# A change to a kernel

A Trainium2 kernel in Tile. Each change is traced through the code before it is run; then its result is given, and at the end why.

## The inputs

From the reference program:

~~~python
D_MODEL = 1024
BATCH = 1
SEQ = 512
DEPTH = 2
RET_HEAD_DIM = 128
RET_WIDTH = D_MODEL // 2
RET_HEADS = RET_WIDTH // RET_HEAD_DIM
HGRN_HEAD_DIM = 128
HGRN_WIDTH = D_MODEL - RET_WIDTH
HGRN_HEADS = HGRN_WIDTH // HGRN_HEAD_DIM
MIX_WIDTH = RET_WIDTH + HGRN_WIDTH
IN_WIDTHS = [RET_WIDTH] * 4 + [HGRN_WIDTH] * 5
IN_COLS = sum(IN_WIDTHS)
RET_CHUNK = 128
HGRN_CHUNK = 64
ROPE_BASE = 10000.0
N_EXPERTS = 16
CAPACITY_FACTOR = 2
EXPERT_FF = 1024
NORM_EPS = 1e-6
kernel_name = "hymba_style_retention_hgrn2_expert_choice_encoder"
_drawn_inputs = setup_inputs
def setup_inputs(seed: int = 0) -> dict:
    key = jax.random.key(seed)
    ks = jax.random.split(key, 14)
    f32 = jnp.float32
    x = jax.random.normal(ks[0], (BATCH, SEQ, D_MODEL), f32)
    norm1_g = 1.0 + 0.02 * jax.random.normal(ks[1], (DEPTH, D_MODEL), f32)
    w_in = jax.random.normal(ks[2], (DEPTH, D_MODEL, IN_COLS), f32) * D_MODEL ** -0.5
    ret_norm_g = 1.0 + 0.02 * jax.random.normal(ks[3], (DEPTH, RET_WIDTH), f32)
    hgrn_norm_g = 1.0 + 0.02 * jax.random.normal(ks[4], (DEPTH, HGRN_WIDTH), f32)
    w_out = jax.random.normal(ks[5], (DEPTH, MIX_WIDTH, D_MODEL), f32) * MIX_WIDTH ** -0.5
    lower_bounds = 0.1 * jax.random.normal(ks[6], (DEPTH, HGRN_WIDTH), f32)
    norm2_g = 1.0 + 0.02 * jax.random.normal(ks[7], (DEPTH, D_MODEL), f32)
    w_router = jax.random.normal(ks[8], (DEPTH, D_MODEL, N_EXPERTS), f32) * D_MODEL ** -0.5
    w_gate = jax.random.normal(ks[9], (DEPTH, N_EXPERTS, D_MODEL, EXPERT_FF), f32) * D_MODEL ** -0.5
    w_up = jax.random.normal(ks[10], (DEPTH, N_EXPERTS, D_MODEL, EXPERT_FF), f32) * D_MODEL ** -0.5
    w_down = jax.random.normal(ks[11], (DEPTH, N_EXPERTS, EXPERT_FF, D_MODEL), f32) * EXPERT_FF ** -0.5
    final_norm_g = 1.0 + 0.02 * jax.random.normal(ks[12], (D_MODEL,), f32)
    return {"x": x, "norm1_g": norm1_g, "w_in": w_in, "ret_norm_g": ret_norm_g,
            "hgrn_norm_g": hgrn_norm_g, "w_out": w_out, "lower_bounds": lower_bounds,
            "norm2_g": norm2_g, "w_router": w_router, "w_gate": w_gate, "w_up": w_up,
            "w_down": w_down, "final_norm_g": final_norm_g}
def setup_inputs(seed=0):
    import zlib
    import numpy as np
    out = dict(_drawn_inputs(seed))
    spreads = {}
    factors = {'ret_norm_g': 8.966,
     'hgrn_norm_g': 8.664,
     'lower_bounds': 7.022,
     'final_norm_g': 8.324,
     'norm2_g': 4.857}
    for name, (base, spread) in spreads.items():
        noise = np.random.default_rng([zlib.crc32(name.encode()), seed]).standard_normal(out[name].shape)
        drawn = base * np.exp(spread * noise) if base else spread * noise
        out[name] = __import__('jax').numpy.asarray(drawn.astype(out[name].dtype))
    for name, factor in factors.items():
        out[name] = (out[name] * factor).astype(out[name].dtype)
    return out
~~~

## The kernel

This version passes the check below. Parts that the changes do not touch are left out, as marked.

~~~python
from collections import deque
from contextlib import ExitStack
import numpy as np
import concourse.bass as bass
import concourse.tile as tile
from concourse import mybir
F32 = mybir.dt.float32
F32R = mybir.dt.float32r
BF = mybir.dt.bfloat16
U8 = mybir.dt.uint8
AF = mybir.ActivationFunctionType
OP = mybir.AluOpType
P = 128
S = 512
D = 1024
NT = S // P
ND = D // P
NH = 4
DEPTH = 2
NE = 16
CAP = 64
EPS = 1e-6
LEVELS = (1, 2, 4, 8, 16, 32, 64)
N_SLOTS = 21
PIECES = ((0, 512), (512, 256), (768, 256))
# ... lines 26 to 39 left out
    scale = P ** -0.5
# ... lines 41 to 55 left out
class Kernel:
    def __init__(self, ctx, tc, a, out, depth=DEPTH, dump=None):
        self.tc, self.nc, self.a, self.out = tc, tc.nc, a, out
        self.depth, self.dump = depth, dump or {}
        pool = lambda name, bufs, **k: ctx.enter_context(tc.tile_pool(name=name, bufs=bufs, **k))
# ... lines 61 to 73 left out
    def slot(self, shape, dt=F32):
        if not self.free:
            raise MemoryError(f"no slot: {[t.name for _, t in self.owner.values()]} {list(self.loaded)}")
        i = self.free.popleft()
        self.n += 1
        t = self.sp.tile([P] + list(shape), dt, tag=f"s{i}", name=f"s{i}_{self.n}")
        self.owner[id(t)] = (i, t)
        return t
    def put(self, *tiles):
        for t in tiles:
            i, _ = self.owner.pop(id(t))
            self.free.append(i)
    def tmp2(self, dt=F32, shape=(512,)):
        self.n += 1
        return self.t2.tile([P] + list(shape), dt, tag="t2", name=f"t2_{self.n}")
    def tmp4(self, shape=(1024,), dt=F32):
        self.n += 1
        return self.t4.tile([P] + list(shape), dt, tag="t4", name=f"t4_{self.n}")
    def small(self, shape, dt=F32, tag=None, bufs=None):
        self.n += 1
        tag = tag or "sm" + "x".join(map(str, shape))
        return self.sm.tile([P] + list(shape), dt, tag=tag, name=f"sm_{self.n}", bufs=bufs)
    def pj(self):
        self.n += 1
        return self.ps.tile([P, 512], F32, tag="pj", name=f"pj_{self.n}", bufs=4)
    def pb(self):
        self.n += 1
        return self.ps.tile([P, 512], F32, tag="pb", name=f"pb_{self.n}", bufs=4)
    def plan(self):
        a = self.a
        for l in range(self.depth):
            for g in self.GROUPS:
                for j in range(2):
                    self.wq.append((("in", l, g, j), a["w_in"][l, j * 512:(j + 1) * 512, g * 512:(g + 1) * 512]
# ... lines 108 to 112 left out
            for q in range(NE // 2):
# ... lines 114 to 118 left out
                if q < NE // 2 - 1:
                    for j in range(4):
                        for e in (2 * q, 2 * q + 1):
                            self.wq.append((("w_down", l, e, j), a["w_down"][l, e, j * 256:(j + 1) * 256, :]
                                            .rearrange("(k p) c -> p k c", p=P), [2, 1024]))
                else:
                    for i, (lo, n) in enumerate(PIECES):
                        m = 1024 // n
                        for j in range(ND // m):
                            self.wq.append((("w_down", l, i, j),
                                            [a["w_down"][l, e, j * m * P:(j + 1) * m * P, lo:lo + n]
                                             .rearrange("(k p) c -> p k c", p=P) for e in (2 * q, 2 * q + 1)],
                                            [2, m, n]))
    def pump(self, reserve=0, until=None, ahead=99, kinds=None):
        while self.wq and (kinds is None or self.wq[0][0][0] in kinds or until is not None) and ((len(self.free) > reserve and len(self.loaded) < ahead
                              and self.early() < self.EARLY) or until is not None):
            key, src, shape = self.wq.popleft()
            t = self.slot(shape)
            for i, part in enumerate(src if isinstance(src, list) else [src]):
                self.nc.sync.dma_start(t[:, i] if isinstance(src, list) else t, part)
            self.loaded[key] = t
            if key == until:
                return
    def early(self):
        return sum(1 for k in self.loaded if k[1] > self.layer)
    def take(self, key):
        if key not in self.loaded:
            self.pump(until=key)
        return self.loaded.pop(key)
    def consts(self):
        nc, a, cp = self.nc, self.a, self.cp
        self.rows = self.tmp2(shape=(P,))[:16]
        nc.sync.dma_start(self.rows, a["norm1_g"].rearrange("l (h p) -> (l h) p", p=P))
        self.ident = cp.tile([P, P], F32, name="ident")
        nc.sync.dma_start(self.ident, a["ident"])
        self.eps = cp.tile([P, 1], F32, name="eps")
        nc.vector.memset(self.eps, EPS)
        self.root()
        self.pick = cp.tile([P, 2, 32], F32, name="pick")
# ... lines 158 to 160 left out
    def norm_gain(self):
        nc = self.nc
        pt = self.pb()
        nc.tensor.transpose(pt[:, :16], self.rows, self.ident[:16, :16])
        self.cols1 = self.cp.tile([P, 16], F32, name="cols1")
        nc.vector.tensor_copy(self.cols1, pt[:, :16])
    def more_consts(self):
        nc, a, cp = self.nc, self.a, self.cp
        q = nc.gpsimd
        rows = self.tmp2(shape=(P,))[:40]
        r = 0
        for nm in ("ret_norm_g", "hgrn_norm_g", "lower_bounds", "norm2_g"):
            n = 16 if nm == "norm2_g" else 8
            q.dma_start(rows[r:r + n], a[nm].rearrange("l (h p) -> (l h) p", p=P))
            r += n
        pt = self.pb()
        nc.tensor.transpose(pt[:, :40], rows, self.ident[:40, :40])
        self.cols = cp.tile([P, 40], F32, name="cols")
        nc.vector.tensor_copy(self.cols, pt[:, :40])
        self.lmask = cp.tile([P, len(LEVELS), P], U8, name="lmask")
        lm = self.tmp4([len(LEVELS), P])
        q.dma_start(lm, a["lmask"])
        nc.gpsimd.tensor_copy(self.lmask, lm)
        for nm, shape in (("slots", [CAP]), ("slotcol", [1]), ("fold", [NE]), ("dec_k", [NH, 2])):
            t = cp.tile([P] + shape, F32, name=nm)
            setattr(self, nm, t)
            q.dma_start(t, a[nm])
        u = self.tmp2(shape=(P,))
        q.dma_start(u, a["upto"])
        self.upto, self.all = cp.tile([P, P], BF, name="upto"), cp.tile([P, P], BF, name="all")
        nc.gpsimd.tensor_copy(self.upto, u)
        nc.gpsimd.memset(self.all, 1.0)
        self.lower_bound()
    def lower_bound(self):
        nc, cp = self.nc, self.cp
        lb = cp.tile([P, 8, 4], F32, name="lbwork")
        l0, l1 = self.cols[:, 16:20], self.cols[:, 20:24]
        v = nc.vector
        v.tensor_tensor(lb[:, 0], l0, l1, op=OP.max)
        v.tensor_tensor(lb[:, 1], l0, lb[:, 0], op=OP.subtract)
        v.tensor_tensor(lb[:, 2], l1, lb[:, 0], op=OP.subtract)
        nc.scalar.activation(lb[:, 1:3], lb[:, 1:3], AF.Exp)
        v.tensor_tensor(lb[:, 3], lb[:, 1], lb[:, 2], op=OP.add)
# ... lines 204 to 206 left out
        v.tensor_tensor(lb[:, 5], lb[:, 1], lb[:, 2], op=OP.add)
        v.tensor_tensor(lb[:, 6], lb[:, 5], lb[:, 1], op=OP.subtract)
        v.tensor_scalar(lb[:, 7], lb[:, 6], -1.0, 1.0, op0=OP.mult, op1=OP.add)
        self.lb, self.omlb = lb[:, 6], lb[:, 7]
    def view(self, t, off, dims):
        return bass.AP(tensor=t.tensor, offset=t.offset + off, ap=[list(t.ap[0])] + [list(d) for d in dims])
    def squares(self, tt, part, lo, n, engine):
        nc = self.nc
        hv, s = self.h[tt // 2][:, tt % 2, lo:lo + n], self.ss[:, part, tt:tt + 1]
        junk = self.tmp2(BF)[:, :n]
        if engine is nc.scalar:
            nc.scalar.activation(junk, hv, AF.Square, accum_out=s)
        else:
            nc.vector.scalar_tensor_tensor(junk, hv, 1.0, hv, op0=OP.mult, op1=OP.mult, accum_out=s)
    def new_squares(self):
        self.ss = self.small([3, NT], tag="ss", bufs=2)
    def root(self):
        self.nc.scalar.activation(self.small([1], tag="root", bufs=1), self.eps, AF.Sqrt)
    def rstd(self, a, b, out=None):
        nc, v = self.nc, self.nc.vector
        w = self.small([4, NT], tag="rstd")[:, :, a:b]
        out = w[:, 3] if out is None else out
        v.scalar_tensor_tensor(w[:, 0], self.ss[:, 0, a:b], D * EPS, self.ss[:, 1, a:b], op0=OP.add, op1=OP.add)
        nc.scalar.activation(w[:, 1], w[:, 0], AF.Sqrt, scale=1.0 / D)
        v.reciprocal(w[:, 1], w[:, 1])
        v.tensor_tensor(w[:, 2], w[:, 1], w[:, 1], op=OP.mult)
        v.scalar_tensor_tensor(w[:, 2], w[:, 2], -0.5 / D, w[:, 0], op0=OP.mult, op1=OP.mult)
        v.scalar_tensor_tensor(out, w[:, 2], 1.5, w[:, 1], op0=OP.add, op1=OP.mult)
        return out
    def load_h(self, src):
        self.h = [self.slot([2, D]) for _ in range(2)]
        for tt in range(NT):
            self.nc.sync.dma_start(self.h[tt // 2][:, tt % 2], src[:, tt])
    def begin(self, l):
        self.mix_layer, self.nsplit, self.parts, self.wo = l, 0, {}, {}
        self.mH, self.mL = [None] * 2, [None] * 2
        self.xg = [self.slot([4, S]) for _ in range(2)]
    def turn_in(self, ks, banks):
        for tt in range(NT):
            for k, pt in zip(ks, banks):
                self.nc.tensor.transpose(pt[:, tt * P:(tt + 1) * P], self.h[tt // 2][:, tt % 2, k * P:(k + 1) * P],
                                         self.ident)
    def gain_in(self, ks, banks, engines):
        nc = self.nc
        for k, pt, e in zip(ks, banks, engines):
            x, g = self.xg[k // 4][:, k % 4], self.cols1[:, 8 * self.mix_layer + k:8 * self.mix_layer + k + 1]
            if e is nc.scalar:
                e.activation(x, pt, AF.Copy, scale=g)
            else:
                e.tensor_scalar(x, pt, g, None, op0=OP.mult)
    def norm1(self, l):
        nc, v = self.nc, self.nc.vector
        if l == 0:
            self.begin(0)
            self.new_squares()
            for tt in range(NT):
                self.squares(tt, 0, 0, 512, nc.scalar)
                self.squares(tt, 1, 512, 512, v)
            self.norm_gain()
            banks = [self.pb() for _ in range(4)] + [self.pj() for _ in range(4)]
            self.turn_in(range(ND), banks)
        r = self.rstd(0, NT)
        if l == 0:
            self.gain_in((0, 1, 2, 4, 3, 5, 6, 7), [banks[k] for k in (0, 1, 2, 4, 3, 5, 6, 7)],
                         (nc.scalar, v, nc.scalar, v, nc.scalar, v, nc.scalar, v))
        else:
            for tt in range(NT):
                nc.sync.dma_start(self.hd[:, tt], self.h[tt // 2][:, tt % 2])
        self.put(*self.h)
        pr = self.pb()
        for tt in range(NT):
            nc.tensor.matmul(pr[:, tt * P:(tt + 1) * P], lhsT=r[:, tt:tt + 1].to_broadcast([P, P]), rhs=self.ident,
                             start=True, stop=True)
        self.xH = [self.slot([4, S], F32R) for _ in range(2)]
        self.xL = [self.slot([4, S], F32R) for _ in range(2)]
        for k in range(ND):
            H, L = self.xH[k // 4][:, k % 4], self.xL[k // 4][:, k % 4]
            x = self.xg[k // 4][:, k % 4]
            v.tensor_tensor(x, x, pr, op=OP.mult)
            nc.scalar.activation(H, x, AF.Copy)
            (nc.gpsimd if k % 2 else v).tensor_tensor(L, x, H, op=OP.subtract)
            if k in (1, 3):
                self.split(k // 2)
        self.put(*self.xg)
    WAIT, RATE = 4, 0.7
    EARLY = 5
    BUDGET = (1.0, 1.0, 1.0, 1.0, 2.2, 1.2)
    GROUPS = (4, 5, 6, 7, 0, 1, 2, 3, 8)
    def split(self, upto):
        nc = self.nc
        while self.nsplit <= min(upto, 4 * len(self.GROUPS) - 1):
            i = self.nsplit
            self.nsplit += 1
            g, j, jj = self.GROUPS[i // 4], i % 4 // 2, i % 2
            if jj == 0:
                self.raw = self.take(("in", self.mix_layer, g, j))
            part = self.slot([2, 2, 512], F32R)
            wh, low = part[:, 0], part[:, 1]
            src = self.raw[:, 2 * jj:2 * jj + 2]
            nc.scalar.activation(wh, src, AF.Copy)
            e = nc.gpsimd if self.GROUPS[i // 4] in (7, 2) and i % 2 else nc.vector
            e.tensor_tensor(low, src, wh, op=OP.subtract)
            self.parts[i] = part
            if jj:
                self.put(self.raw)
    def proj(self, n, natural, evacuate):
        nc = self.nc
        pg = [self.pj() for _ in range(4)]
        for q in range(4):
            self.split(4 * n + q + 1)
            part = self.parts.pop(4 * n + q)
            wh, low = part[:, 0], part[:, 1]
            for c in range(4):
                cs = slice(c * P, (c + 1) * P)
                for k2 in range(2):
                    k = 2 * q + k2
                    H, L = wh[:, k2], low[:, k2]
                    xh, xl = self.xH[k // 4][:, k % 4], self.xL[k // 4][:, k % 4]
                    if natural:
                        ops = ((xh[:, cs], H), (xh[:, cs], L), (xl[:, cs], H))
                    else:
                        ops = ((H[:, cs], xh), (H[:, cs], xl), (L[:, cs], xh))
                    for i, (lhsT, rhs) in enumerate(ops):
                        nc.tensor.matmul(pg[c], lhsT=lhsT, rhs=rhs, start=(k == 0 and i == 0),
                                         stop=(k == ND - 1 and i == 2))
                if q == 3:
                    evacuate(c, pg[c])
                if c == 3:
                    self.put(part)
                yield
    def forget(self, l, d, c, ps):
        nc = self.nc
        F, K = self.F[c // 2][:, c % 2, d], self.K[c // 2][:, c % 2, d]
        nc.scalar.activation(F, ps, AF.Sigmoid)
        nc.scalar.activation(K, ps, AF.Sigmoid, scale=-1.0)
        if l > 0:
            lb, om = self.lb[:, c:c + 1], self.omlb[:, c:c + 1]
            nc.vector.tensor_scalar(F, F, om, lb, op0=OP.mult, op1=OP.add)
            nc.vector.tensor_scalar(K, K, om, None, op0=OP.mult)
    def silu_q(self, c, ps):
        nc = self.nc
        if c == 0:
            self.q = self.slot([NH, S])
        sg = self.tmp2()
        nc.scalar.activation(sg, ps, AF.Sigmoid)
        nc.vector.scalar_tensor_tensor(self.q[:, c], ps, P ** -0.5, sg, op0=OP.mult, op1=OP.mult)
    def copy_out(self, name, c, ps):
        if c == 0:
            setattr(self, name, self.slot([NT, 512]))
        self.nc.scalar.activation(getattr(self, name)[:, c], ps, AF.Copy)
    def gate_out(self, name, row, c, ps):
        nc = self.nc
        if c == 0:
            setattr(self, name, self.slot([NH, S]))
        sg = self.tmp2()
        nc.scalar.activation(sg, ps, AF.Sigmoid)
        nc.vector.scalar_tensor_tensor(getattr(self, name)[:, c], ps, self.cols[:, row + c:row + c + 1], sg,
                                       op0=OP.mult, op1=OP.mult)
    def rotate(self, name, c, ps):
        nc = self.nc
        if c == 0:
            setattr(self, name, self.slot([NH, S]))
        dst = getattr(self, name)[:, c]
        sw = self.tmp2()
        nc.scalar.activation(sw[0:64], ps[64:128], AF.Copy)
        nc.scalar.activation(sw[64:128], ps[0:64], AF.Copy)
        nc.vector.tensor_tensor(dst, ps, self.rope[:, 0], op=OP.mult)
        nc.gpsimd.tensor_tensor(sw, sw, self.rope[:, 1], op=OP.mult)
        nc.vector.tensor_tensor(dst, dst, sw, op=OP.add)
    def level_keys(self, kt, k0, m):
        kv = kt.rearrange("p (j two i) -> p j two i", two=2, i=m)
        for e in range(2):
            src = k0[:, 1 - e].rearrange("p (j two i) -> p j two i", two=2, i=m)[:, :, e]
            self.nc.scalar.activation(kv[:, :, e], src, AF.Copy)
        return kt
    def hgrn_pair(self, hp):
        nc, v = self.nc, self.nc.vector
        heads = (2 * hp, 2 * hp + 1)
        F, K = self.F[hp], self.K[hp]
        Q = self.slot([2, 2, S])
        AT, T, Tn, kd, kt, B = {}, {}, {}, {}, {}, {}
        for c in heads:
            hh = c % 2
            B[c] = self.slot([4, S])
            kd[c], AT[c], Tn[c] = B[c][:, 0], B[c][:, 2].rearrange("p (b t) -> p b t", b=NT), B[c][:, 3]
            v.tensor_tensor(kd[c], K[:, hh, 0], K[:, hh, 1], op=OP.add)
            v.tensor_tensor(Q[:, hh], F[:, hh], self.q[:, None, c].to_broadcast([P, 2, S]), op=OP.mult)
            kt[c] = self.level_keys(B[c][:, 1], K[:, hh], 1)
            T[c] = (F[:, hh], S)
            yield 1.75
        for c in heads:
            sc = self.pb().rearrange("p (b t) -> p b t", b=NT)
            for b in range(NT):
                bs = slice(b * P, (b + 1) * P)
                nc.tensor.matmul(sc[:, b], lhsT=kd[c][:, bs], rhs=self.q[:, c, bs], start=True, stop=True)
            v.tensor_tensor(AT[c], sc, self.ident[:, None, :].to_broadcast([P, NT, P]), op=OP.mult)
            yield 0.65
        for n, m in enumerate(LEVELS):
            J = S // (2 * m)
            for c in heads:
                hh = c % 2
                q0, k0 = Q[:, hh], K[:, hh]
                sc = self.pb().rearrange("p (b t) -> p b t", b=NT)
                for b in range(NT):
                    qv = self.view(q0, b * P, [[2 * m, P // (2 * m)], [S + m, 2], [1, m]])
# ... lines 412 to 423 left out
                n2 = S // (2 * m)
                dst, ds = (Tn[c], n2) if n % 2 == 0 else (F[:, hh], S)
                te = bass.AP(tensor=t.tensor, offset=to, ap=[list(t.ap[0]), [ts, 2], [2, J]])
                td = bass.AP(tensor=t.tensor, offset=to + 1, ap=[list(t.ap[0]), [ts, 2], [2, J]])
                dv = bass.AP(tensor=dst.tensor, offset=dst.offset, ap=[list(dst.ap[0]), [ds, 2], [1, J]])
                nc.gpsimd.tensor_tensor(dv, te, td, op=OP.mult)
                T[c] = (dst, ds)
                yield 1.9
        W = {}
        for c in heads:
            part = lambda x: x[:, :3 * P].rearrange("p (b t) -> p b t", b=3)
            W[c] = [part(B[c][:, 0]), part(B[c][:, 1]), part(F[:, c % 2, 0]), part(F[:, c % 2, 1])]
        for c in heads:
            hh = c % 2
            for d in range(2):
                pk = self.pb().rearrange("p (b t) -> p b t", b=NT)
                for i in range(3):
                    b = i + 1 - d
                    nc.tensor.transpose(pk[:, i], K[:, hh, d, b * P:(b + 1) * P], self.ident)
                nc.scalar.activation(W[c][d], pk[:, :3], AF.Copy)
            yield 0.4
        for c in heads:
            t, ts = T[c]
            self.states(W[c], self.v2, c, lambda d, b: t[:, d * ts + b:d * ts + b + 1])
            yield 1.0
        for c in heads:
            hh = c % 2
            if self.oh is None:
                self.oh = self.slot([NH, S])
            po = self.tile_outputs(W[c], self.v2, c, AT[c], Q[:, hh, 0, :3 * P], Q[:, hh, 1, P:])
            yield 0.5
            nc.scalar.activation(self.oh[:, c], po, AF.Copy)
            self.put(B[c])
        self.put(F, K, Q)
    def states(self, W, val, c, decay):
        nc, v = self.nc, self.nc.vector
        for d in (1, 0):
            pu = self.pb().rearrange("p (b t) -> p b t", b=NT)
            for i in range(3):
                b = i + 1 - d
                nc.tensor.matmul(pu[:, i], lhsT=W[d][:, i], rhs=val[:, b, c * P:(c + 1) * P], start=True, stop=True)
            st = W[2 + d]
            order = (0, 1, 2) if d else (2, 1, 0)
            nc.scalar.activation(st[:, order[0]], pu[:, order[0]], AF.Copy)
            for i0, i in zip(order, order[1:]):
                b = i + 1 - d
                v.scalar_tensor_tensor(st[:, i], st[:, i0], decay(d, b), pu[:, i], op0=OP.mult, op1=OP.add)
    def tile_outputs(self, W, val, c, AT, qb, qf):
        nc = self.nc
        po = self.pb()
        for b in range(NT):
            ops = [(val[:, b, c * P:(c + 1) * P], AT[:, b])]
            if b > 0:
                ops.append((W[3][:, b - 1], qf[:, (b - 1) * P:b * P]))
            if b < NT - 1:
                ops.append((W[2][:, b], qb[:, b * P:(b + 1) * P]))
            for i, (lhsT, rhs) in enumerate(ops):
                nc.tensor.matmul(po[:, b * P:(b + 1) * P], lhsT=lhsT, rhs=rhs, start=(i == 0), stop=(i == len(ops) - 1))
        return po
    def hgrn(self):
        for hp in range(2):
            yield from self.hgrn_pair(hp)
        self.put(self.q, self.v2)
    def head_rstd(self):
        nc = self.nc
        pn = self.pb()
        for c in range(NH):
            nc.tensor.matmul(pn[32 * c:32 * c + 32], lhsT=self.pick[:, 0], rhs=self.rsq[c], start=True, stop=c > 0)
        nc.tensor.matmul(pn[:32], lhsT=self.pick[:, 1], rhs=self.hsq, start=False, stop=True)
        self.rr = self.tmp2()
        nc.scalar.activation(self.rr, pn, AF.Sqrt, scale=1.0 / P, bias=self.eps)
        yield 1.0
        nc.vector.reciprocal(self.rr, self.rr)
        yield 3.3
    def row(self, r):
        pt = self.pb()
        g = 32 * (r // 32)
        self.nc.tensor.matmul(pt, lhsT=self.view(self.ident[g:g + 32], r, [[0, P]]), rhs=self.rr[g:g + 32], start=True,
                              stop=True)
        return pt
    def retention(self):
# ... lines 505 to 510 left out
        W, X, AT = {}, {}, {}
        def keys(c):
            sc, pk = self.pb().rearrange("p (b t) -> p b t", b=NT), self.pb().rearrange("p (b t) -> p b t", b=NT)
            X[c] = self.slot([4, 3, P])
            W[c], AT[c] = [X[c][:, i] for i in range(4)], self.tmp2(shape=(NT, P))
            for b in range(NT):
                bs = slice(b * P, (b + 1) * P)
                nc.tensor.transpose(pk[:, b], self.rk[:, c, bs], self.ident)
                nc.tensor.matmul(sc[:, b], lhsT=self.rk[:, c, bs], rhs=self.rq[:, c, bs], start=True, stop=True)
            for d in range(2):
                nc.scalar.activation(W[c][d], pk[:, 1 - d:4 - d], AF.Copy, scale=self.dec_k[:, c, 1 - d:2 - d])
            nc.vector.tensor_tensor(AT[c], sc, dec_in[:, c, None].to_broadcast([P, NT, P]), op=OP.mult)
        def states(c):
            g = float((1.0 - 2.0 ** (-5.0 - c)) ** P)
            self.states(W[c], self.rv, c, lambda d, b: g)
            q = self.rq[:, c].rearrange("p (b t) -> p b t", b=NT)
            for d in range(2):
                nc.gpsimd.tensor_tensor(W[c][d], q[:, d:d + 3], dec_q[:, c, 1 - d, None].to_broadcast([P, 3, P]),
                                        op=OP.mult)
        def out(c):
            zb, zf = (W[c][d].rearrange("p b t -> p (b t)") for d in range(2))
            po = self.tile_outputs(W[c], self.rv, c, AT[c], zb, zf)
            nc.scalar.activation(self.ro[:, c], po, AF.Copy)
            self.rsq[c] = AT[c].rearrange("p b t -> p (b t)")
            nc.scalar.activation(self.rsq[c], po, AF.Square)
            self.put(X[c])
# ... lines 537 to 568 left out
    def mix_out(self, row, c, ps):
# ... lines 570 to 577 left out
        for i in (c - 1, c) if c == NH - 1 else (c - 1,):
            if i >= 0:
                H, L = self.mH[1][:, i], self.mL[1][:, i]
# ... lines 581 to 595 left out
    def lead(self, gen, side=None, budget=0.0):
        credit = 0.0
        for _ in gen:
            self.pump(0, ahead=2, kinds=("in", "out"))
            credit += budget
            while side is not None and credit > 0.0:
                cost = next(side, None)
                if cost is None:
                    break
                credit -= cost
    def mixer(self, l):
# ... lines 607 to 618 left out
        self.hsq = self.t2.tile([P, S], F32, name=f"hsq{l}", tag="tn", bufs=1)
        hg = self.hgrn()
        B = self.BUDGET
# ... lines 622 to 625 left out
        for _ in hg:
            pass
        wo = self.wout_split(l)
        def eighth():
            yield from self.retention()
            for _ in range(4):
                yield next(wo)
        side = eighth()
        self.lead(self.proj(7, False, lambda c, ps: self.gate_out("rg", 4 * l, c, ps)), side, B[4])
        for _ in side:
            pass
        def ninth():
            yield from self.norms()
            yield from wo
        side = ninth()
        self.lead(self.proj(8, False, lambda c, ps: self.mix_out(8 + 4 * l, c, ps)), side, B[5])
        for _ in side:
# ... lines 643 to 647 left out
    def output(self, l):
# ... lines 649 to 653 left out
        rows = self.t2.tile([P, S], F32, tag="tn", name=f"rows{l}", bufs=1)
# ... lines 655 to 657 left out
        def step(credit):
            while work and next(work[0], True):
                work.popleft()
            while self.later and credit > 0.0:
                cost = next(self.later[0], None)
                if cost is None:
                    self.later.popleft()
                else:
                    credit -= cost
            return min(credit, 0.0)
        credit = 0.0
        for tt, f in ((0, 0), (1, 0), (0, 1), (1, 1), (2, 0), (2, 1), (3, 0), (3, 1)):
            ts, fs = slice(tt * P, (tt + 1) * P), slice(f * 512, (f + 1) * 512)
            po = self.pj()
            for k in range(ND):
                xh, xl = mH[k // 4][:, k % 4, ts], mL[k // 4][:, k % 4, ts]
                H, L = (w[:, k % 4] for w in self.wo[f, k // 4])
# ... lines 675 to 691 left out
    def turn(self, tt, f):
        nc = self.nc
        if f == 0:
            self.hT[tt] = self.tmp4([ND, P])
        pt = self.pb()
        for k in range(4):
            nc.tensor.transpose(pt[:, k * P:(k + 1) * P],
                                self.h[tt // 2][:, tt % 2, (4 * f + k) * P:(4 * f + k + 1) * P], self.ident)
        nc.scalar.activation(self.hT[tt][:, 4 * f:4 * f + 4], pt.rearrange("p (k t) -> p k t", k=4), AF.Copy)
        yield
    def router_weights(self, l):
        nc = self.nc
        self.g2 = self.cols[:, 24 + 8 * l:32 + 8 * l]
        raw = self.tmp2(shape=(ND, NE))
        nc.gpsimd.dma_start(raw, self.a["w_router"][l].rearrange("(k p) e -> p k e", p=P))
        self.wr = self.small([ND, 32], tag="wr", bufs=1)
        nc.gpsimd.memset(self.wr, 0.0)
        nc.gpsimd.tensor_tensor(self.wr[:, :, :NE], raw, self.g2[:, :, None].to_broadcast([P, ND, NE]), op=OP.mult)
    def affinity(self, tt):
# ... lines 711 to 713 left out
        pt = self.pb()[:, :P]
# ... lines 715 to 727 left out
        nc.scalar.activation(a, pl, AF.Exp, scale=r, bias=mx[:, 0:1], accum_out=mx[:, 1:2])
# ... lines 729 to 732 left out
        for _ in range(self.WAIT if tt < NT - 1 else 1):
            yield
        pt = self.pb()[:NE, :P]
# ... lines 736 to 739 left out
        if tt == 3:
            self.later.append(self.largest(best[:, 0, :CAP], pt))
            yield
        nc.scalar.activation(self.aff[:, tt * P:(tt + 1) * P], pt, AF.Copy)
        if tt == 1:
            self.later.append(self.largest(best[:, 0, :CAP], self.aff[:, :2 * P]))
        elif tt == 2:
            self.later.append(self.largest(best[:, 1, :CAP], best[:, 0]))
    def largest(self, dst, src):
        v = self.nc.vector
        w = self.tmp2()[:NE, :src.shape[1]]
        for i in range(CAP // 8):
            m8 = dst[:, 8 * i:8 * i + 8]
            v.max(m8, src)
            if i < CAP // 8 - 1:
                v.match_replace(w, m8, src, -1.0)
            src = w
            yield 0.25 + src.shape[1] / 400
    def select(self, l):
        nc, v = self.nc, self.nc.vector
        best = self.best
        a, b = best[:, 1, :CAP], best[:, 0, :CAP]
        last = self.small([1], tag="last", bufs=1)[:NE]
        v.tensor_tensor(a, a, self.view(b, CAP - 1, [[-1, CAP]]), op=OP.max)
        v.tensor_reduce(last, a, axis=mybir.AxisListType.X, op=OP.min)
        pt = self.pb()[:, :NE]
        nc.tensor.transpose(pt, last.to_broadcast([NE, P]), self.ident[:NE, :NE])
        G = self.small([2, NT, NE], BF, tag="G", bufs=1)
        edge = pt[:, None, :].to_broadcast([P, NT, NE])
        v.tensor_tensor(G[:, 0], self.affN, edge, op=OP.is_gt)
        v.tensor_tensor(G[:, 1], self.affN, edge, op=OP.is_equal)
        c = self.small([3, 2, NE], BF, tag="c", bufs=1)
        v.tensor_tensor(c[:, 0], G[:, :, 0], G[:, :, 1], op=OP.add)
        v.tensor_tensor(c[:, 1], c[:, 0], G[:, :, 2], op=OP.add)
        v.tensor_tensor(c[:, 2, 0], c[:, 1, 0], G[:, 0, 3], op=OP.add)
        pc = self.pb()[:, :2 * NT * NE].rearrange("p (a t e) -> p a t e", a=2, t=NT)
        mm = lambda o, w, x, start=False, stop=False: nc.tensor.matmul(o, lhsT=w, rhs=x, start=start, stop=stop)
        mm(pc, self.upto, G, start=True)
        mm(pc[:, :, 1], self.all, G[:, :, 0])
        mm(pc[:, :, 2], self.all, c[:, 0])
        mm(pc[:, :, 3], self.all, c[:, 1])
        mm(pc[:, 1], self.all, c[:, 2, 0, None].to_broadcast([P, NT, NE]), stop=True)
        pos = self.small([2, NT, NE], tag="posN", bufs=1)
        v.tensor_tensor(pos, G, pc, op=OP.mult)
        self.posN = pos[:, 0]
        v.scalar_tensor_tensor(self.posN, pos[:, 0], -1.0, pos[:, 1], op0=OP.add, op1=OP.add)
    def positions(self, l):
        nc = self.nc
        pt = self.pb()
        for tt in range(NT):
            nc.tensor.transpose(pt[:NE, tt * P:(tt + 1) * P], self.posN[:, tt], self.ident)
        nc.scalar.activation(self.pos, pt[:NE], AF.Copy)
    def gather(self, q):
        nc, v = self.nc, self.nc.vector
        oh = self.tmp2(shape=(NT, 2, CAP))
        for tt in range(NT):
            for e in range(2):
                v.tensor_scalar(oh[:, tt, e], self.slots, self.posN[:, tt, 2 * q + e:2 * q + e + 1],
                                self.r2[:, tt:tt + 1], op0=OP.is_equal, op1=OP.mult)
        yield
        xe = self.tmp4([ND, P])
        self.xe[q] = xe
        for k in range(0, ND, 2):
            pt = self.pb()
            for i in range(2):
                for tt in range(NT):
# ... lines 806 to 808 left out
            v.tensor_tensor(xe[:, k:k + 2], pt[:, :2 * P].rearrange("p (k c) -> p k c", k=2),
                            self.g2[:, k:k + 2, None].to_broadcast([P, 2, P]), op=OP.mult)
            yield
    def pair_rows(self, out, q, rows, at):
        for e in range(2):
            col = self.view(self.ident[at:at + NE], at + 2 * q + e, [[0, CAP]])
            self.nc.tensor.matmul(out[e * CAP:(e + 1) * CAP], lhsT=col, rhs=rows, start=True, stop=True)
    def where(self, q):
        nc, v = self.nc, self.nc.vector
        pp = self.pb()
        self.pair_rows(pp, q, self.pos, 32)
        ohT = self.tmp2(F32R)
        v.tensor_scalar(ohT, pp, self.slotcol, None, op0=OP.is_equal)
        pa = self.pb()
        self.pair_rows(pa, q, self.aff, 0)
        gate = self.small([1], tag="gate")
        junk = self.tmp2()
        v.scalar_tensor_tensor(junk, pa, 1.0, ohT, op0=OP.mult, op1=OP.mult, accum_out=gate)
        return ohT, gate
    def expert_pair(self, l, q, gather, before):
        nc, v = self.nc, self.nc.vector
        final = q == NE // 2 - 1
        xe = self.xe[q]
        pg = [self.pj() for _ in range(4)]
        for j in range(4):
            for n, nm in enumerate(("w_gate", "w_up")):
                W = [self.take((nm, l, 2 * q + e, j)) for e in range(2)]
                for k2 in range(2):
                    k = 2 * j + k2
                    for f in range(2):
                        for e in range(2):
                            nc.tensor.matmul(pg[n + 2 * f][e * CAP:(e + 1) * CAP], lhsT=xe[:, k, e * CAP:(e + 1) * CAP],
                                             rhs=W[e][:, k2, f * 512:(f + 1) * 512], start=(k == 0),
                                             stop=(k == ND - 1))
                self.put(*W)
                if q == 1 and j == n == 0:
                    self.acc = [self.slot([2, D]) for _ in range(2)]
                self.pump(0)
            if j == 0:
# ... lines 848 to 855 left out
            if q == 0:
                next(self.first, None)
        hid, hT = self.tmp4(), self.tmp4([ND, P])
        for f in range(2):
            hv = hid[:, f * 512:(f + 1) * 512]
            sg = self.tmp2()
            nc.scalar.activation(sg, pg[2 * f], AF.Sigmoid)
            v.tensor_tensor(sg, sg, pg[2 * f], op=OP.mult)
            v.tensor_tensor(hv, sg, pg[2 * f + 1], op=OP.mult)
        for _ in gather:
            pass
        for f in range(2):
            pt = self.pb()
            for k in range(4):
                nc.tensor.transpose(pt[:, k * P:(k + 1) * P], hid[:, (4 * f + k) * P:(4 * f + k + 1) * P], self.ident)
            nc.scalar.activation(hT[:, 4 * f:4 * f + 4], pt.rearrange("p (k c) -> p k c", k=4), AF.Copy)
        yH, yL = [], []
        def weigh(lo, n, py):
            if lo == 0:
                yH.append(self.tmp4(dt=F32R))
                yL.append(self.tmp4(dt=F32R))
            cs = slice(lo, lo + n)
            nc.scalar.activation(yH[0][:, cs], py, AF.Copy, scale=gate)
            v.scalar_tensor_tensor(yL[0][:, cs], py, gate, yH[0][:, cs], op0=OP.mult, op1=OP.subtract)
        def spread(tt, lo, n):
            cs = slice(lo, lo + n)
            pc = self.pb()[:, :n]
            for y in yH[0], yL[0]:
                nc.tensor.matmul(pc, lhsT=ohT[:, tt * P:(tt + 1) * P], rhs=y[:, cs], start=(y is yH[0]), stop=(y is yL[0]))
            dst = (self.h if q >= NE // 2 - 2 else self.acc)[tt // 2][:, tt % 2, cs]
            if q == 0:
                nc.scalar.activation(dst, pc, AF.Copy)
            else:
                v.tensor_tensor(dst, dst, pc, op=OP.add)
        def rest():
            for tt in range(NT):
                for f in range(2):
                    spread(tt, f * 512, 512)
                    yield
        if final:
            last = l == self.depth - 1
            if last:
                self.final_gain()
            else:
                self.begin(l + 1)
                self.split(1)
            self.root()
            self.new_squares()
            for i, (lo, n) in enumerate(PIECES):
                py = self.pb()[:, :n]
                m = 1024 // n
                for j in range(ND // m):
                    W = self.take(("w_down", l, i, j))
                    for k2 in range(m):
                        k = m * j + k2
                        for e in range(2):
                            nc.tensor.matmul(py[e * CAP:(e + 1) * CAP], lhsT=hT[:, k, e * CAP:(e + 1) * CAP],
                                             rhs=W[:, e, k2], start=(k == 0), stop=(k == ND - 1))
                    self.put(W)
                    self.pump(0)
                    if i > 0 and j == 1 and not last:
                        self.turn_pieces(i - 1)
                    if i > 0 and j == 0:
                        for tt in range(NT):
                            spread(tt, *PIECES[i - 1])
                            self.squares(tt, i - 1, *PIECES[i - 1], nc.scalar)
                            if last and i == 1:
                                nc.gpsimd.tensor_tensor(self.ys[tt // 2][:, tt % 2, :PIECES[0][1]], self.h[tt // 2][:, tt % 2, :PIECES[0][1]],
                                                        self.gf[:, :PIECES[0][1]], op=OP.mult)
                weigh(lo, n, py)
            v.tensor_tensor(self.ss[:, 0], self.ss[:, 0], self.ss[:, 1], op=OP.add)
            for tt in range(NT):
                spread(tt, lo, n)
                self.squares(tt, 1, lo, n, nc.scalar)
            if not last:
                self.turn_pieces(len(PIECES) - 1)
            return iter(())
        py = [self.pb() for _ in range(2)]
        for j in range(4):
            W = [self.take(("w_down", l, 2 * q + e, j)) for e in range(2)]
            for k2 in range(2):
                k = 2 * j + k2
                for f in range(2):
                    for e in range(2):
                        nc.tensor.matmul(py[f][e * CAP:(e + 1) * CAP], lhsT=hT[:, k, e * CAP:(e + 1) * CAP],
                                         rhs=W[e][:, k2, f * 512:(f + 1) * 512], start=(k == 0), stop=(k == ND - 1))
            self.put(*W)
            self.pump(0)
        if q == NE // 2 - 2:
            for tt in range(NT):
                hv = self.h[tt // 2][:, tt % 2]
                nc.gpsimd.tensor_tensor(hv, hv, self.acc[tt // 2][:, tt % 2], op=OP.add)
            self.put(*self.acc)
            self.pump(0)
        for f in range(2):
            weigh(f * 512, 512, py[f])
        return rest()
    def turn_pieces(self, i):
        lo, n = PIECES[i]
        ks = range(lo // P, (lo + n) // P)
        banks = [self.pj() for _ in ks]
        self.turn_in(ks, banks)
        self.gain_in(ks, banks, [(self.nc.scalar, self.nc.vector)[k % 2] for k in ks])
    def ffn(self, l):
        self.select(l)
        self.xe = {}
        self.first = self.gather(0)
        next(self.first)
        next(self.first)
        rest = iter(())
        n = NE // 2
        for q in range(n):
            rest = self.expert_pair(l, q, self.gather(q + 1) if q + 1 < n else iter(()), rest)
    def final_gain(self):
        self.gf = self.slot([2, D])[:, 0]
        row = self.a["final_norm_g"]
        self.nc.gpsimd.dma_start(self.gf, bass.AP(tensor=row.tensor, offset=row.offset, ap=[[0, P], [1, D]]))
        self.ys = [self.slot([2, D]) for _ in range(2)]
    def final(self):
        nc = self.nc
        out = self.out.rearrange("b (t p) d -> p (b t) d", p=P)
        n = PIECES[0][1]
        for b in range(0, NT, 2):
            r = self.rstd(b, b + 2)
            for tt in (b, b + 1):
                y, h = self.ys[tt // 2][:, tt % 2], self.h[tt // 2][:, tt % 2]
                rt = r[:, tt - b:tt - b + 1]
                nc.scalar.activation(y[:, :n], y[:, :n], AF.Copy, scale=rt)
                nc.vector.scalar_tensor_tensor(y[:, n:], h[:, n:], rt, self.gf[:, n:], op0=OP.mult, op1=OP.mult)
                nc.sync.dma_start(out[:, tt], y)
    def body(self):
        self.plan()
        self.xv = self.a["x"].rearrange("b (t p) d -> p (b t) d", p=P)
        self.hd = self.dp.tile([S, D], F32, name="hd").rearrange("(t p) d -> p t d", p=P)
# ... lines 990 to 992 left out
        for l in range(self.depth):
            self.layer = l
            self.mixer(l)
            if "mix" in self.dump and l == self.depth - 1:
                self.final_gain()
                for tt in range(NT):
                    nc = self.nc
                    nc.gpsimd.tensor_tensor(self.ys[tt // 2][:, tt % 2, :512], self.h[tt // 2][:, tt % 2, :512],
                                            self.gf[:, :512], op=OP.mult)
                break
            self.ffn(l)
        self.final()
_INS = ["x", "norm1_g", "w_in", "ret_norm_g", "hgrn_norm_g", "w_out", "lower_bounds", "norm2_g", "w_router",
        "w_gate", "w_up", "w_down", "final_norm_g"]
def body(tc, a, out, **kw):
    with ExitStack() as ctx:
        k = Kernel(ctx, tc, a, out, **kw)
        ctx.enter_context(tc.manual_schedule())
        k.body()
def kernel(**inputs):
# ... lines 1013 to 1018 left out
    for n, v in host.items():
        arrays[f"in_{n}_dram"] = v
        aps[n] = nc.dram_tensor(f"in_{n}_dram", v.shape, mybir.dt.from_np(v.dtype), kind="ExternalInput").ap()
    out = nc.dram_tensor("out_0_dram", (1, S, D), F32, kind="ExternalOutput").ap()
    with tile.TileContext(nc) as tc:
        body(tc, aps, out)
    r = run_bass_kernel_spmd(nc, [arrays], core_ids=[0])
    return r.results[0]["out_0_dram"]
~~~

## The check

Each version is built for the chip and then run in the instruction-level simulator with its race detector on. The run must end, and the outputs must be finite and agree with the reference within bounds. A version can fail by a data race, a semaphore race, a deadlock, NaN or inf, wrong values, a read of memory that it has not written, or a refusal by the build. The simulator fills memory that was never written with NaN and refuses most reads of bytes that still belong to an earlier tile. Tile gives a tile its slot at its first write; tiles of one tag take their slots in the order in which the code first writes them, while other ready work may be reordered; a deadlock over slots is found when the kernel is built.

## Change 1, to the kernel above

~~~diff
--- before.py
+++ after.py
@@ -240,54 +240,64 @@
     def begin(self, l):
         self.mix_layer, self.nsplit, self.parts, self.wo = l, 0, {}, {}
         self.mH, self.mL = [None] * 2, [None] * 2
-        self.xg = [self.slot([4, S]) for _ in range(2)]
+        self.turned = {}
     def turn_in(self, ks, banks):
         for tt in range(NT):
             for k, pt in zip(ks, banks):
                 self.nc.tensor.transpose(pt[:, tt * P:(tt + 1) * P], self.h[tt // 2][:, tt % 2, k * P:(k + 1) * P],
                                          self.ident)
-    def gain_in(self, ks, banks, engines):
-        nc = self.nc
-        for k, pt, e in zip(ks, banks, engines):
-            x, g = self.xg[k // 4][:, k % 4], self.cols1[:, 8 * self.mix_layer + k:8 * self.mix_layer + k + 1]
-            if e is nc.scalar:
-                e.activation(x, pt, AF.Copy, scale=g)
-            else:
-                e.tensor_scalar(x, pt, g, None, op0=OP.mult)
+        self.turned.update(zip(ks, banks))
+    def gain1(self, k):
+        return self.cols1[:, 8 * self.mix_layer + k:8 * self.mix_layer + k + 1]
+    def evacuate_turned(self, k, x, engine):
+        if engine is self.nc.scalar:
+            engine.activation(x, self.turned[k], AF.Copy, scale=self.gain1(k))
+        else:
+            engine.tensor_scalar(x, self.turned[k], self.gain1(k), None, op0=OP.mult)
+        self.turned[k] = (x,)
     def norm1(self, l):
         nc, v = self.nc, self.nc.vector
         if l == 0:
             self.begin(0)
             self.new_squares()
+            self.norm_gain()
+            banks = [self.pj() for _ in range(4)] + [self.pb() for _ in range(4)]
+            self.turn_in(range(ND), banks)
             for tt in range(NT):
                 self.squares(tt, 0, 0, 512, nc.scalar)
                 self.squares(tt, 1, 512, 512, v)
-            self.norm_gain()
-            banks = [self.pb() for _ in range(4)] + [self.pj() for _ in range(4)]
-            self.turn_in(range(ND), banks)
         r = self.rstd(0, NT)
         if l == 0:
-            self.gain_in((0, 1, 2, 4, 3, 5, 6, 7), [banks[k] for k in (0, 1, 2, 4, 3, 5, 6, 7)],
-                         (nc.scalar, v, nc.scalar, v, nc.scalar, v, nc.scalar, v))
+            self.evacuate_turned(4, self.tmp2(), nc.scalar)
         else:
-            for tt in range(NT):
-                nc.sync.dma_start(self.hd[:, tt], self.h[tt // 2][:, tt % 2])
-        self.put(*self.h)
+            for t in self.h:
+                nc.gpsimd.dma_start(self.hd[:, 2 * self.h.index(t):2 * self.h.index(t) + 2], t)
+            self.put(*self.h)
+        self.split(0)
         pr = self.pb()
         for tt in range(NT):
             nc.tensor.matmul(pr[:, tt * P:(tt + 1) * P], lhsT=r[:, tt:tt + 1].to_broadcast([P, P]), rhs=self.ident,
                              start=True, stop=True)
+        rb = self.tmp2()
+        nc.scalar.activation(rb, pr, AF.Copy)
         self.xH = [self.slot([4, S], F32R) for _ in range(2)]
         self.xL = [self.slot([4, S], F32R) for _ in range(2)]
         for k in range(ND):
             H, L = self.xH[k // 4][:, k % 4], self.xL[k // 4][:, k % 4]
-            x = self.xg[k // 4][:, k % 4]
-            v.tensor_tensor(x, x, pr, op=OP.mult)
+            t = self.turned.pop(k)
+            if k % 2 == 0:
+                pair = self.tmp4([2, S])
+            x = pair[:, k % 2]
+            if isinstance(t, tuple):
+                v.tensor_tensor(x, t[0], rb, op=OP.mult)
+            else:
+                v.scalar_tensor_tensor(x, t, self.gain1(k), rb, op0=OP.mult, op1=OP.mult)
             nc.scalar.activation(H, x, AF.Copy)
             (nc.gpsimd if k % 2 else v).tensor_tensor(L, x, H, op=OP.subtract)
             if k in (1, 3):
                 self.split(k // 2)
-        self.put(*self.xg)
+        if l > 0:
+            self.put(self.xg)
     WAIT, RATE = 4, 0.7
     EARLY = 5
     BUDGET = (1.0, 1.0, 1.0, 1.0, 2.2, 1.2)
@@ -304,7 +314,7 @@
             wh, low = part[:, 0], part[:, 1]
             src = self.raw[:, 2 * jj:2 * jj + 2]
             nc.scalar.activation(wh, src, AF.Copy)
-            e = nc.gpsimd if self.GROUPS[i // 4] in (7, 2) and i % 2 else nc.vector
+            e = nc.gpsimd if self.GROUPS[i // 4] in (7, 2) and i % 2 or i == 0 else nc.vector
             e.tensor_tensor(low, src, wh, op=OP.subtract)
             self.parts[i] = part
             if jj:
@@ -898,7 +908,7 @@
                 self.final_gain()
             else:
                 self.begin(l + 1)
-                self.split(1)
+                self.xg = self.slot([4, S])
             self.root()
             self.new_squares()
             for i, (lo, n) in enumerate(PIECES):
@@ -953,9 +963,10 @@
     def turn_pieces(self, i):
         lo, n = PIECES[i]
         ks = range(lo // P, (lo + n) // P)
-        banks = [self.pj() for _ in ks]
-        self.turn_in(ks, banks)
-        self.gain_in(ks, banks, [(self.nc.scalar, self.nc.vector)[k % 2] for k in ks])
+        self.turn_in(ks, [(self.pb if k > 5 else self.pj)() for k in ks])
+        if i == 1:
+            for k in ks:
+                self.evacuate_turned(k, self.xg[:, k % 4], (self.nc.scalar, self.nc.vector)[k % 2])
     def ffn(self, l):
         self.select(l)
         self.xe = {}
~~~

### Trace

1. The hunks in order.
   - `begin`: drops the two `xg` slots and adds the dict `turned`.
   - `turn_in`: records k → PSUM bank. `gain_in` becomes `gain1` plus `evacuate_turned`, which reads one bank into SBUF and replaces the entry by a tuple.
   - `norm1`: `norm_gain` and the transposes precede the squares. Layer 0 banks are 4 `pj` then 4 `pb`; k=4 is evacuated to a `t2` tile. The `hd` stores become two gpsimd DMAs, and `put(*self.h)` moves into the `else`. `split(0)` comes earlier. New `rb` (tag `t2`) and `pair` (tag `t4`) are added. `xg` is put only for l > 0.
   - `split`: gpsimd for i == 0.
   - `expert_pair`: one `xg` slot replaces `split(1)`.
   - `turn_pieces`: k > 5 uses `pb`, otherwise `pj`; evacuation happens only for i == 1.

2. Layer 0 banks. `norm_gain` takes the first `pb` and frees it with the copy to `cols1`. `banks` then takes pj for k=0..3 and pb for k=4..7. The fourth of these pb tiles can take the bank freed by the `cols1` copy, which depends on none of the later tiles. `turn_in` fills each bank in four 128-column transposes, 512 fp32, exactly one 2 KiB bank.

3. Can `pr` in layer 0 get a bank? It is one more `pb` while k=4..7 hold all four. `self.evacuate_turned(4, self.tmp2(), nc.scalar)` comes before it, reads bank 4, and sets `self.turned[4] = (x,)`, so no later instruction reads that bank. Its release needs only the transposes and the ACT copy. `pr` therefore gets a bank, and `rb` copies it out. This one closes.

4. Operands of the new loop. For k=0, `v.scalar_tensor_tensor(x, t, self.gain1(k), rb, ...)` has one PSUM tensor input (t), a [P,1] SBUF scalar, and SBUF `rb`. The Trainium skill's PSUM page allows a VectorE instruction at most one PSUM tensor input, and this keeps that. For k=4 both `t[0]` and `rb` are SBUF. At k=7, `pair[:, 1]` was allocated at k=6. `pair` is 2*512*4 = 4 KiB, the size of a default `t4` tile. All start at partition 0. gpsimd reads `x` and `H` in SBUF only, and in `split` at i=0 it reads `src` and `wh`, also SBUF. These are legal.

5. Slots in layer 0. `put(*self.h)` no longer runs for l = 0. The old code freed those two slots for the mixer, and a later `load_h` takes two new ones. Does the pool of `N_SLOTS = 21` run out? Two slots stay owned after the residual is reloaded, leaving 19. The reload call, `output` and parts of `mixer`, `wout_split` and `retention` are left out, so the peak cannot be formed. It stays an open risk of a `MemoryError` while the code is traced.

6. The `hd` stores: `self.hd[:, 0:2]` and `[:, 2:4]` from [P,2,D] tiles match in shape, and the following `put` only returns the Python slot; Tile orders the later writer behind the DMA. Closed.

7. Layer change: final pair of layer 0, `q == 7`. `pg` takes four `pj` tiles; their last readers are the sigmoid and the products into `hid`, all before the `w_down` loop. So the four pj banks become free.
   - At i=1, j=1: `turn_pieces(0)`, lo=0, n=512, ks = 0..3. All are k ≤ 5, so four `pj` tiles are taken and written by the transposes. `if i == 1` is false, so nothing evacuates them. `turned[0..3]` still names PSUM.
   - At i=2, j=1: `turn_pieces(1)`, lo=512, n=256, ks = 4, 5. Neither is > 5, so both call `self.pj()`: the fifth and sixth `pj` tiles since `pg`.
   - After the loop: `turn_pieces(2)`, ks = 6, 7, two `pb` tiles, also unevacuated.

8. Can the `pj` tile of k=4 get a slot? `pj` has `bufs=4`, and four live tiles k=0..3 hold them. What is the last reader of bank 0? Only `norm1(1)`: `t = self.turned.pop(k)` and then `v.scalar_tensor_tensor(x, t, self.gain1(k), rb, ...)`. No printed line between reads those banks. The language rule is that a tile releases its slot after all its accessors, so bank 0 stays held until that VectorE instruction.

9. What does that read need? It needs `rb`, which needs `pr`, whose matmuls are TensorE instructions that the code writes after the transposes of k=4 and k=5. `pr` also takes `r`, which needs `ss`, which includes the squares of the last piece. Those need `spread(tt, lo, n)` for i=2, whose matmuls also follow `turn_pieces(1)` in program order. The kernel runs under `tc.manual_schedule()`, and the Trainium skill's TensorE page says MATMULs start and complete in program order, with only LDWEIGHTS pulled ahead. The k=4 transpose thus stands in front of the matmuls that would lead to its own bank being freed.

10. Could reordering by the scheduler escape this? The norm1 loop for k=0 could get its slot freed only if `pr` ran before the k=4 transpose. Under reordering, `spread` and `pr` could move ahead on TensorE. However, as written, the evacuation `self.evacuate_turned(k, self.xg[:, k % 4], ...)` of k=4 and 5 is queued on ACT and VectorE ahead of the i=2 `weigh`, the last squares and the norm1 reads. Under `manual_schedule` the written order appears to hold. In that order there is a cycle: transpose k=4 → slot of k=0 → norm1 read → `rb` → `pr` → behind transpose k=4 on TensorE.

11. The evacuation that runs copies only k=4 and 5 into `xg[:, 0:2]`, after their transposes. It releases the tiles of k=4 and 5, not those of k=0..3, so it cannot break the cycle. The `xg` indices 0 and 1 are in bounds, and `put(self.xg)` takes one tile. The remaining `pb` demand (two held for k=6, 7, plus `pr`) fits in four.

12. Weighing. The `pj` cycle follows from printed lines: four banks, four unread tiles held to norm1 of layer 1, and a fifth writer ahead of their readers. It is met when slots are assigned at build. The unreturned `h` slots of layer 0 could raise `MemoryError` earlier during tracing, but their peak rests on unseen lines. The forecast is a deadlock over the `pj` slots at the layer change.

Verdict before the run: it deadlocks (chance of passing: 4 in 100).

### Result

The version deadlocked.

~~~text
DeadlockException: Deadlock detected!
Tile pj_829_4918 (needed by I-4920, InstMatmult from kernel.py::247) is waiting for a slot of tag 'pj' of pool 'psum' (bufs=4); all of that tag's slots are held by pj_816_4855, pj_817_4856, pj_818_4857, pj_819_4858.
If the tiles on a line above must be live at the same time, raise bufs= for their tag or give some of them another tag.
  line 1034, in kernel: with tile.TileContext(nc) as tc:
~~~

## Trying a fix

Step 8 found this fault: `pj_816` to `pj_819` are the unread banks of k=0..3, and `pj_829` is k=4 in `turn_pieces(1)`, first written by I-4920 in `turn_in`. Blocks 4 and 5 need banks outside `pj`; `pb` has them and both are evacuated at once.

~~~diff
--- before.py
+++ after.py
@@ -964,5 +964,5 @@
         lo, n = PIECES[i]
         ks = range(lo // P, (lo + n) // P)
-        self.turn_in(ks, [(self.pb if k > 5 else self.pj)() for k in ks])
+        self.turn_in(ks, [(self.pb if k > 3 else self.pj)() for k in ks])
         if i == 1:
             for k in ks:
~~~

Only k=0..3 now hold `pj`. In `pb`, the i=2 `py`, one spread bank and k=4, 5 make four at most; k=4, 5 are copied to `xg` before `weigh`. Later k=6, 7 and `pr` make three. The message came at the scheduling exit, so tracing met no `MemoryError`. The remaining risk is a deadlock over `t2` or `t4` in layer 1's `norm1`, or a hidden value fault. Chance of passing: 86 in 100.

The patched version passed the check.

The run confirms that moving k=4 and 5 to `pb` closes the slot cycle and that no later `t2`, `t4` or value fault fails the check; the patched version was not run on a chip. The patch cures the fault for the check. It keeps the change whole. Evacuating k=0..3 early as well as k=4 and 5 would need more SBUF room.

## Why change 1 failed

The rule that decides the case is the language's slot rule: a tile's slot is free only after its last accessor. Where that accessor depends on work queued behind the tile that waits for the slot, written order can never free it.

In the kernel before the change `turn_pieces` used `pj` for every k, 6 and 7 included, but `gain_in` read every bank into the two `xg` slots right after the transposes.

On a chip. The build stops while the instructions are being ordered, so no program exists and nothing reaches a chip.

The trace in hindsight. The forecast was right. Steps 7 to 9 decided it, and they hold: four unread `pj` tiles, a fifth written, and the reader behind it.

Step 5 rested on left-out lines. Its doubt, a `MemoryError` from the `h` slots that layer 0 does not return, is answered by the last run: the patched version still keeps `self.put(*self.h)` in the `else`, and it passed.

Step 10 was hedged on `manual_schedule` ("appears to hold"); the message shows that the build found no way round. Step 3's layer 0 bank count and step 11's `pb` count agree with the pass.

To carry over. When a change leaves PSUM tiles unevacuated until a later phase, list for each pool tag the tiles still live at every later first write, and check whether their last reader, or anything that it needs, is queued behind that write on the same engine or needs its result.
